# Widening the pre-normalised first FFN block group from four output tiles to six, with its weight packing, PSUM banks and step schedule

A Trainium2 kernel in Tile, reviewed for correctness before it was run.

## The reference

~~~python
import jax, jax.numpy as jnp
from jax import lax
import numpy as np
D_MODEL = 2048
BATCH = 1
SEQ = 256
DEPTH = 1
DEC_BATCH = 8
DEC_SEQ = 4
PAST_LEN = 2048
PAGE_SIZE = 128
CONV_DIM = D_MODEL // 2
CONV_GROUPS = 8
CONV_WIDTH = 3
SG_DIM = D_MODEL // 2
SG_GROUPS = 8
SG_HEAD = SG_DIM // SG_GROUPS
CHUNK = 128
D_FF = -(-8 * D_MODEL // (3 * 256)) * 256
N_MOD = 6
EPS = 1e-6
IN_SPLITS = (CONV_DIM, CONV_DIM, CONV_DIM, SG_DIM, SG_DIM, D_MODEL, D_MODEL)
IN_COLS = sum(IN_SPLITS)
kernel_name = "hybrid_shortconv_gmlp_decoder_step"
def _rms(x, gain):
    xf = x.astype(jnp.float32)
    y = xf * lax.rsqrt(jnp.mean(xf * xf, axis=-1, keepdims=True) + EPS)
    return (y * gain.astype(jnp.float32)).astype(x.dtype)
def _layer(x, c, conv_prefix, chunk, g_mix, g_ffn, w_ada, b_ada, w_in, w_conv, g_v, w_sg, b_sg,
           w_pa, w_pb, w_out, w_ffn_in, w_ffn_out):
    n, s, _ = x.shape
    mod = (jax.nn.silu(c) @ w_ada + b_ada).reshape(n, N_MOD, 1, D_MODEL)
    sh_m, sc_m, gt_m, sh_f, sc_f, gt_f = [mod[:, i] for i in range(N_MOD)]
    h = _rms(x, g_mix) * (1 + sc_m) + sh_m
    proj = h @ w_in
    idx = np.cumsum(IN_SPLITS)[:-1].tolist()
    b_gate, c_gate, hc, u, v, ga, gb = jnp.split(proj, idx, axis=-1)
    z = c_gate * hc
    zfull = jnp.concatenate([conv_prefix.astype(z.dtype), z], axis=1)
    conv = sum(w_conv[k] * zfull[:, k:k + s] for k in range(CONV_WIDTH))
    ya = b_gate * conv
    u = jax.nn.gelu(u)
    v = _rms(jax.nn.gelu(v), g_v)
    vg = v.reshape(n, s // chunk, chunk, SG_GROUPS, SG_HEAD)
    w_causal = jnp.tril(w_sg[:, :chunk, :chunk])
    sp = jnp.einsum('gts,bnsgc->bntgc', w_causal, vg) + b_sg[:, :chunk].T[None, None, :, :, None]
    yb = u * sp.reshape(n, s, SG_DIM)
    merged = jax.nn.sigmoid(ga) * (ya @ w_pa) + jax.nn.sigmoid(gb) * (yb @ w_pb)
    x = x + gt_m * (merged @ w_out)
    h2 = _rms(x, g_ffn) * (1 + sc_f) + sh_f
    gate, up = jnp.split(h2 @ w_ffn_in, 2, axis=-1)
    x = x + gt_f * ((jax.nn.silu(gate) * up) @ w_ffn_out)
    conv_state = zfull[:, -(CONV_WIDTH - 1):]
    v_rows = vg[:, -1]
    return x, conv_state, v_rows
def setup_inputs(seed: int = 0) -> dict:
    key = jax.random.key(seed)
    ks = jax.random.split(key, 24)
    nrm = lambda k, shape, scale: jax.random.normal(k, shape, jnp.float32) * scale
    L = DEPTH
    return {
        "x_prompt": nrm(ks[0], (BATCH, SEQ, D_MODEL), 1.0),
        "x_sample": nrm(ks[1], (DEC_BATCH, DEC_SEQ, D_MODEL), 1.0),
        "state_conv": nrm(ks[2], (L, DEC_BATCH, CONV_WIDTH - 1, CONV_DIM), 1.0),
        "c_prompt": nrm(ks[3], (BATCH, D_MODEL), 1.0),
        "c_sample": nrm(ks[4], (DEC_BATCH, D_MODEL), 1.0),
        "g_mix": 1.0 + nrm(ks[5], (L, D_MODEL), 0.02),
        "g_ffn": 1.0 + nrm(ks[6], (L, D_MODEL), 0.02),
        "w_ada": nrm(ks[7], (L, D_MODEL, N_MOD * D_MODEL), 0.5 * D_MODEL ** -0.5),
        "b_ada": nrm(ks[8], (L, N_MOD * D_MODEL), 0.02),
        "w_in": nrm(ks[9], (L, D_MODEL, IN_COLS), D_MODEL ** -0.5),
        "w_conv": nrm(ks[10], (L, CONV_WIDTH, CONV_DIM), CONV_WIDTH ** -0.5),
        "g_v": 1.0 + nrm(ks[11], (L, SG_DIM), 0.02),
        "w_sg": nrm(ks[12], (L, SG_GROUPS, CHUNK, CHUNK), CHUNK ** -0.5),
        "b_sg": 1.0 + nrm(ks[13], (L, SG_GROUPS, CHUNK), 0.02),
        "w_pa": nrm(ks[14], (L, CONV_DIM, D_MODEL), CONV_DIM ** -0.5),
        "w_pb": nrm(ks[15], (L, SG_DIM, D_MODEL), SG_DIM ** -0.5),
        "w_out": nrm(ks[16], (L, D_MODEL, D_MODEL), D_MODEL ** -0.5),
        "w_ffn_in": nrm(ks[17], (L, D_MODEL, 2 * D_FF), D_MODEL ** -0.5),
        "w_ffn_out": nrm(ks[18], (L, D_FF, D_MODEL), D_FF ** -0.5),
        "g_final": 1.0 + nrm(ks[19], (D_MODEL,), 0.02),
    }
def reference(x_prompt, x_sample, state_conv, c_prompt, c_sample, g_mix, g_ffn, w_ada, b_ada,
              w_in, w_conv, g_v, w_sg, b_sg, w_pa, w_pb, w_out, w_ffn_in, w_ffn_out, g_final):
    xp, xs = x_prompt, x_sample
    conv_p, conv_s, sgv_p, sgv_s = [], [], [], []
    for l in range(DEPTH):
        params = (g_mix[l], g_ffn[l], w_ada[l], b_ada[l], w_in[l], w_conv[l], g_v[l], w_sg[l],
                  b_sg[l], w_pa[l], w_pb[l], w_out[l], w_ffn_in[l], w_ffn_out[l])
        zero_prefix = jnp.zeros((xp.shape[0], CONV_WIDTH - 1, CONV_DIM), xp.dtype)
        xp, cp, vp = _layer(xp, c_prompt, zero_prefix, CHUNK, *params)
        xs, cs, vs = _layer(xs, c_sample, state_conv[l], xs.shape[1], *params)
        conv_p.append(cp); conv_s.append(cs); sgv_p.append(vp); sgv_s.append(vs)
    y_prompt = _rms(xp, g_final)
    y_sample = _rms(xs, g_final)
    return (y_prompt, y_sample, jnp.stack(conv_p), jnp.stack(conv_s), jnp.stack(sgv_p), jnp.stack(sgv_s))
_drawn_inputs = setup_inputs
def setup_inputs(seed=0):
    import zlib
    import numpy as np
    out = dict(_drawn_inputs(seed))
    spreads = {}
    factors = {'g_ffn': 8.0, 'g_v': 7.889, 'b_sg': 24.519, 'g_final': 8.369}
    for name, (base, spread) in spreads.items():
        noise = np.random.default_rng([zlib.crc32(name.encode()), seed]).standard_normal(out[name].shape)
        drawn = base * np.exp(spread * noise) if base else spread * noise
        out[name] = __import__('jax').numpy.asarray(drawn.astype(out[name].dtype))
    for name, factor in factors.items():
        out[name] = (out[name] * factor).astype(out[name].dtype)
    return out
~~~

## The kernel before

This version passed the check below.

Parts that the change does not touch are left out, as marked.

~~~python
from contextlib import ExitStack
import numpy as np
import concourse.bass as bass
from concourse import mybir
F32 = mybir.dt.float32
F32R = mybir.dt.float32r
ALU = mybir.AluOpType
AF = mybir.ActivationFunctionType
P = 128
D = 2048
T = 288
TP = 256
TU = T + 10
NB = 8
NS = 4
NC = 9
DFF = 5632
SLOTS = 93
RAW = 5
SEG = 4
SPB = 4
RAWX = 48
LONG = 40
TOK = 12
GK = 0.7978845608028654
GC = 0.044715
EPS = 1e-6
C_BADA, C_GMIX, C_SEL, C_SELK, C1_END = np.cumsum([0, 96, 16, 36, 18]).tolist()
C_GFFN, C_GFIN, C_WCONV, C_STATE, C_ID, C_MASK, C_MASKS, C2_END = np.cumsum(
    [0, 16, 16, 24, 128, 128, 128, 32]
).tolist()
ADA_UNITS = [
    ("aA", (16, 16, 0, 0), 1, 4),
    ("aB", (17, 17, 1, 1), 3, 2),
    ("aC", (20, 22, 4, 6), 2, 2),
    ("aE", (24, 28, 8, 12), 4, 1),
    ("a2", (32, 36, 40, 44), 4, 1),
    ("a3", (48, 52, 56, 60), 4, 1),
    ("a4", (64, 68, 72, 76), 4, 1),
    ("a5", (80, 84, 88, 92), 4, 1),
]
STREAMS = {
    "wA": (0, 1, 8),
    "wB": (1, 3, 4),
    "wC": (1, 7, 2),
    "wE": (4, 4, 4),
    "wD": (8, 8, 2),
    "pa": (0, 8, 2),
    "pb": (0, 8, 2),
    "wo": (0, 16, 1),
    "fk": (0, 4, 4),
    "fi": (0, 16, 1),
    "f0": (0, 11, 1),
    "f1": (11, 11, 1),
    "f2": (22, 11, 1),
    "f3": (33, 11, 1),
}
def decoder_kernel(tc, d):
    nc = tc.nc
    with ExitStack() as es:
        def pool(name, bufs=1, **kw):
            return es.enter_context(tc.tile_pool(name=name, bufs=bufs, **kw))
        pc = pool("const")
        pw = pool("wstream")
        pslot = pool("slots", SLOTS)
        ptmp = pool("tmp", 5)
        pps = pool("psum", 4, space=bass.MemoryType.PSUM)
        _body(tc, nc, d, pc, pw, pslot, ptmp, pps)
def _body(tc, nc, d, pc, pw, pslot, ptmp, pps):
    ids = [0]
    def nm(s):
        ids[0] += 1
        return f"{s}_{ids[0]}"
    def const(name, shape, dt=F32):
        return pc.tile(shape, dt, tag=name, name=name)
    def slot(dt=F32, shape=(P, T)):
        return pslot.tile(list(shape), dt, tag="s", name=nm("s"), padded_shape=[P, TU])
    def tmp(n=T):
        return ptmp.tile([P, n], F32, tag="t", name=nm("t"), padded_shape=[P, TU])
    def psmain():
        return pps.tile([P, 512], F32, tag="main", name=nm("pm"), bufs=4)
    def psmisc():
        return pps.tile([P, 512], F32, tag="misc", name=nm("px"), bufs=3)
    def behind(i):
        return tc.issue_after(i.ins) if i is not None else ExitStack()
    class Pinned:
        def __init__(self, eng):
# ... lines 88 to 97 left out
    V, A, G, PE, SY = Pinned(nc.vector), Pinned(nc.scalar), nc.gpsimd, nc.tensor, Pinned(nc.sync)
# ... lines 99 to 131 left out
        V.tensor_scalar(cs[:, :, :NC], ctt, 0.5, None, ALU.mult)
    mod = const("mod", [P, 96, NC])
    gm1 = const("gm1", [P, 16, NC])
    gm2 = const("gm2", [P, 16, NC])
    zout = const("zout", [P, 8, 18])
    class SquareSum:
        def __init__(self):
            self.acc, self.last = None, None
        def add_parts(self, a, cuts):
            V.tensor_tensor(self.acc, self.acc, self.last, ALU.add)
            q = self.last = tmp()
            def square(i):
                A.activation(q[:, cuts[i] : cuts[i + 1]], a[:, cuts[i] : cuts[i + 1]], AF.Square)
            return square
        def add(self, a):
            q = tmp() if self.last is not None else ptmp.tile([P, T], F32, tag="acc", name=nm("acc"), bufs=1)
            A.activation(q, a, AF.Square)
            if self.last is not None:
                if self.acc is None:
                    self.acc = self.last
                else:
                    V.tensor_tensor(self.acc, self.acc, self.last, ALU.add)
            self.last = q
    TB = (0, 128, T - P)
    def token_rstd3(ss, n, fill=None):
        r = ptmp.tile([P, 3], F32, tag="r", name=nm("r"), bufs=2)
        if fill:
            e = ptmp.tile([P, 3], F32, tag="e", name=nm("e"), bufs=2)
        sums = []
        if not fill:
            V.tensor_tensor(ss.acc, ss.acc, ss.last, ALU.add)
        for a in (ss.acc, ss.last) if fill else (ss.acc,):
            ps = psmisc()
            for c, t0 in enumerate(TB):
                i = chained(PE.matmul, ps[:, c : c + 1], a[:, t0 : t0 + P], ones[:, 0:1], start=True, stop=True)
            sums.append(ps)
            if fill:
                warm(fill[len(sums) - 1], i)
        if fill:
            V.tensor_scalar(e, sums[0][:, :3], 1.0 / n, EPS, ALU.mult, ALU.add)
            V.scalar_tensor_tensor(r, sums[1][:, :3], 1.0 / n, e, ALU.mult, ALU.add)
        else:
            V.tensor_scalar(r, sums[0][:, :3], 1.0 / n, EPS, ALU.mult, ALU.add)
        G.tensor_tensor(r, r, mhalf, ALU.pow)
        return r
    def rstd_bcast(r):
        ps = psmisc()
        for c, t0 in enumerate(TB):
            S["bc"] = PE.matmul(
                ps[:, t0 : t0 + P], r[:, c : c + 1].to_broadcast([P, P]), ident, start=True, stop=True
            )
        return ps[:, :T]
    def sam(ap):
        return ap.rearrange("p (b s) -> p b s", s=NS)
    def bc4(ap):
        return ap.unsqueeze(2).to_broadcast([P, NB, NS])
    def turn(t, n=T):
        return t[:, :n].rearrange("p (a b) -> p b a", a=2)
    def halves(t, n=T):
        return t[:, :n].rearrange("p (a b) -> p a b", a=2)
    def parity(t, n=T):
        return t[:, :n].rearrange("p (b a) -> p a b", a=2)
    def upper(a, n=T):
        hi = slot(F32R, (P, n))
        A.copy(halves(hi, n), parity(a, n))
        return hi
    def lower(a, hi, n=T):
        lo = slot(F32R, (P, n))
        V.tensor_tensor(halves(lo, n), parity(a, n), halves(hi.bitcast(F32), n), ALU.subtract)
        return lo
    def split(a, n=T):
        hi = upper(a, n)
        return hi, lower(a, hi, n)
# ... lines 205 to 215 left out
    def warm(n, after=None):
        ps = psmisc()
        with behind(after):
            for _ in range(n):
                PE.matmul(ps[:, :P], ones, ones, start=True, stop=True)
    def scaled(k, gm, columns):
# ... lines 222 to 225 left out
        G.memset(a[:, T + NC :], 0.0)
        return split(a, TU)
    class Modulate:
        def __init__(self, k, gm, sh0, rb, out):
# ... lines 230 to 242 left out
    def modulate(ks, get, gm, sh0, out):
# ... lines 244 to 256 left out
        for i in range(n + 2):
            if i < n:
                ts[i] = get(ks[i])
            if 1 <= i <= n:
                affine(ks[i - 1], ts.pop(i - 1))
            if i >= 2:
                finish_(ks[i - 2])
# ... lines 264 to 280 left out
    class Ada(Step):
# ... lines 282 to 286 left out
        def load(self):
            self.ks = 2 if self.fb[0] == self.fb[1] else 1
            if self.apart:
                self.raw = [slot(shape=(P, 256)) for _ in range(8)]
# ... lines 291 to 294 left out
            self.raw = pw.tile([P, n], F32, tag="raw", name=nm("raw"), bufs=RAW, padded_shape=[P, 2048])
            SY.dma_start(self.raw, d[self.name][self.blk])
        def split(self):
            pass
        def run(self):
            w, ks = self.nq * 128, self.ks
            if self.blk == 0:
                Ada.cur[self.name] = pps.tile([P, 512], F32, tag="ada", name=nm("ada"), bufs=1)
            acc = Ada.cur[self.name]
            for k, h in [(k, h) for k in range(self.nk // ks) for h in range(1 + self.apart)]:
                for j in range(4):
# ... lines 306 to 308 left out
                    with behind(S.get("pe")):
                        self.last = in_order(
                            PE.matmul(
                                acc[32 * j : 32 * j + 32, c],
                                cs[:, kt, :],
                                self.raw[2 * j + h] if self.apart else self.raw[:, o : o + w],
                                start=(kt < ks),
                                stop=(kt >= 16 - ks),
# ... lines 317 to 325 left out
        def out(self):
            w = self.nq * 128
            self.ev = ptmp.tile([P, 512], F32, tag="ev", name=nm("ev"), bufs=1)
            A.copy(self.ev[:, :w], Ada.cur[self.name][:, :w])
        def fin(self, pe=lambda op, *args, **kw: op(*args, **kw)):
            w, ks, ev = self.nq * 128, self.ks, self.ev
            ps = psmisc()
            if ks == 1:
                for q in range(self.nq):
                    pe(PE.transpose, ps[:, 128 * q : 128 * q + 128], ev[:, 128 * q : 128 * q + 128], ident)
                ng, pv = 4, ps[:, :w].rearrange("p (q j i) -> p q j i", j=4, i=32)[:, :, :, :NC]
            else:
                c = 2 * NC
                for q in range(self.nq):
# ... lines 340 to 349 left out
    class Blk(Step):
        def __init__(self, name, idx, rhs, sink, n=T):
# ... lines 352 to 355 left out
            self.segs = [(s, min(n, s + self.per)) for s in range(0, n, self.per)]
            self.his, self.parts, self.then = [], [], {}
            self.cuts = self.mate = self.wide = None
            self.apart = False
        def load(self, at=0, n=None):
            size = self.nk * self.nm * 128
            if self.apart:
# ... lines 363 to 365 left out
                return
            if self.mate is not None:
                self.raw = self.mate.both[:, size:]
            elif at == 0:
                self.both = pw.tile([P, self.wide or size], F32, tag="raw", name=nm("raw"), bufs=RAW, padded_shape=[P, 2048])
                self.raw = self.both[:, :size]
            a, b = at * 128, (size if n is None else (at + n) * 128)
            SY.dma_start(self.raw[:, a:b], d[self.name][self.idx][:, a:b])
        def high_pool(self):
            self.high(G.tensor_copy)
        def high(self, copy=A.copy):
            s, e = self.segs[len(self.his)]
            hi = pw.tile([P, (e - s) * 128], F32R, tag="hi", name=nm("hi"), bufs=SPB, padded_shape=[P, SEG * 128])
# ... lines 379 to 385 left out
        def low(self):
            i = len(self.parts) // self.per
            (s, e), hi = self.segs[i], self.his[i]
            lo = pw.tile([P, (e - s) * 128], F32R, tag="lo", name=nm("lo"), bufs=SPB, padded_shape=[P, SEG * 128])
            for a, b, raw in self.spans(s, e):
                V.tensor_tensor(lo[:, a:b], raw, hi[:, a:b].bitcast(F32), ALU.subtract)
            for i in range(e - s):
                self.parts.append((hi[:, i * 128 : i * 128 + 128], lo[:, i * 128 : i * 128 + 128]))
        def split(self):
            while len(self.his) < len(self.segs):
                self.high()
                self.low()
        def sinks(self, j, ps):
            self.sink(self.idx * self.nm + j, ps)
            for f in self.then.get(j, ()):
                f()
        def run(self):
            cuts = self.cuts or [0, self.nk]
            acc = {}
            for a, b, j in [(a, b, j) for a, b in zip(cuts, cuts[1:]) for j in range(self.nm)]:
                ps = acc[j] if a else acc.setdefault(j, psmain())
                for k in range(a, b):
                    wh, wl = self.parts[j * self.nk + k]
# ... lines 409 to 411 left out
                        PE.matmul(ps[:, : self.n], wh, ah, start=first, stop=False)
                    PE.matmul(ps[:, : self.n], wh, al, start=False, stop=False)
                    self.last = in_order(PE.matmul(ps[:, : self.n], wl, ah, start=False, stop=last))
                if b == self.nk:
                    self.sinks(j, ps)
    class FirstBlk(Blk):
        def run(self):
            ah, al = (turn(t, self.n) for t in self.rhs(0))
            cuts = [0] + list(range(2, self.nm + 1))
            for a, b in zip(cuts, cuts[1:]):
                pss = [psmain() for _ in range(a, b)]
                for n in range(3):
                    for i, ps in enumerate(pss):
                        wh, wl = self.parts[a + i]
                        w, r = ((wh, ah), (wl, ah), (wh, al))[n]
                        with behind(S.get("pe")):
                            self.last = in_order(
                                PE.matmul(ps[:, : self.n], w, r, start=n == 0, stop=n == 2)
                            )
                for i, ps in enumerate(pss):
                    self.sinks(a + i, ps)
    class KBlk(Blk):
        def run(self):
            if self.idx == 0:
                S["kps"] = [psmain() if j else psmisc() for j in range(self.nm)]
            nb = 16 // self.nk
            for k in range(self.nk):
                ah, al = (turn(t, TU) for t in self.rhs(self.idx * self.nk + k))
                first, last = self.idx + k == 0, self.idx == nb - 1 and k == self.nk - 1
                for j in range(self.nm):
                    ps = S["kps"][j]
                    wh, wl = self.parts[k * self.nm + j]
                    PE.matmul(ps[:, :TU], wh, ah, start=first, stop=False)
                    PE.matmul(ps[:, :TU], wh, al, start=False, stop=False)
                    self.last = PE.matmul(ps[:, :TU], wl, ah, start=False, stop=last)
                    for f in self.then.get((k, j), ()):
                        f()
            if self.idx == nb - 1:
                for j, ps in enumerate(S.pop("kps")):
                    self.sink(j, ps)
    class Do(Step):
        def __init__(self, f):
            self.f = f
        def load(self):
            pass
        split = load
        def run(self):
            self.f()
    units = {u[0]: u for u in ADA_UNITS}
    def ada(name):
        u = units[name]
        return [Ada(u, b) for b in range(16 // u[3])]
    S = {"strict": True}
    def square(k, eng):
        q = sq[k] = slot()
        if eng is A:
            A.activation(q, x[:, k, :], AF.Square)
        else:
            G.tensor_tensor(q, x[:, k, :], x[:, k, :], ALU.mult)
    def sums1():
        ps = S["sq"] = psmisc()
        with behind(S["pe"]):
            for k in range(16):
                j = k % 4
                i = PE.matmul(
                    ps[32 * j : 32 * j + 32, :T],
                    ones[:, :32],
                    sq.pop(k),
                    start=(k < 4),
                    stop=(k >= 12),
# ... lines 482 to 488 left out
    def rstd1():
        q = S["sqo"]
        r = S["r1"] = ptmp.tile([P, 3], F32, tag="r", name=nm("r"), bufs=2)
        ps = psmisc()
        with behind(S["pe"]):
            for c, t0 in enumerate(TB):
# ... lines 495 to 498 left out
    def norm1():
        with behind(S["pe"]):
            ps = rstd_bcast(S["r1"])
        in_order(S["bc"])
        S["rb1"] = ptmp.tile([P, T], F32, tag="rb", name=nm("rb"), bufs=1)
# ... lines 504 to 520 left out
    def later():
        S["rbl"] = ptmp.tile([P, T], F32, tag="acc", name=nm("acc"), bufs=1)
# ... lines 523 to 525 left out
    def rescale(m0, m1, rb="rb1", pace=None):
        def f():
            if pace is not None:
                with behind(S["aff"]):
                    S["aff"] = G.tensor_copy(tick, part[pace][:, 0:1])
            for m in range(m0, m1):
# ... lines 532 to 534 left out
                G.tensor_tensor(sam(a[:, TP:T]), sam(a[:, TP:T]), bc4(a[:, T + 1 : T + NC]), ALU.add)
        return Do(f)
    xe, sq = {}, {}
    h1 = {}
# ... lines 539 to 551 left out
    def norms_ahead(k0, k1):
        return Do(lambda: ahead.update({k: later_norm(k) for k in range(k0, k1)}))
    def norm_h1(k):
        return ahead.pop(k) if k in ahead else later_norm(k)
    def mk_h1(k0, k1):
        return Do(lambda: modulate(range(k0, k1), norm_h1, gm1, 0, h1))
    part = {}
    def sinkA(m, ps):
# ... lines 560 to 591 left out
    def mix_conv(j):
# ... lines 593 to 597 left out
        zs = ptmp.tile([P, NB, 6], F32, tag="zs", name=nm("zs"), bufs=2)
# ... lines 599 to 610 left out
        V.tensor_tensor(o, o, b, ALU.mult)
        ya[j] = split(o)
        if j == 7:
            G.dma_start(d["o_z"], zout)
    def v_stats():
        r = S["rv"] = token_rstd3(S["accv"], 4096)
        V.tensor_scalar(r, r, 0.5, None, ALU.mult)
        S["gv"] = []
# ... lines 619 to 622 left out
    def v_transpose(i):
        def f():
            rv = S["rv"]
            for tb, t0 in enumerate(TB):
                ps = psmisc()
                for q in range(2):
                    a = part[32 + 2 * i + q]
# ... lines 630 to 641 left out
            for k in (32 + 2 * i, 33 + 2 * i):
                part.pop(k)
        return f
    def sg_load():
# ... lines 646 to 659 left out
    def spatial(i):
        def f():
            w, b = wsg.pop(i)
            pss = []
            for q in range(2):
                ps = psmisc()
                sl = slice(128 * q, 128 * q + 128)
                chained(PE.matmul, ps[:, 0:128], vn[0, i][:, sl], w[:, q, :], start=True, stop=True)
# ... lines 668 to 672 left out
            for tb in range(3):
                vn.pop((tb, i))
        def gate(g, q, b, ps):
            t = tmp()
# ... lines 677 to 685 left out
            V.scalar_tensor_tensor(t, t, 0.5, u2[g], ALU.mult, ALU.mult)
            yb[g] = split(t)
            part.pop(24 + g)
        return f
    m1, mg = {}, {}
    def sink_pa(m, ps):
        a = part.pop(40 + m)
        V.scalar_tensor_tensor(a, a, 1.0, ps[:, :T], ALU.add, ALU.mult)
        m1[m] = a
    def sink_pb(m, ps):
        b = part.pop(56 + m)
        V.scalar_tensor_tensor(b, b, 1.0, ps[:, :T], ALU.add, ALU.mult)
        a = m1.pop(m)
        V.tensor_tensor(a, a, b, ALU.add)
        mg[m] = split(a)
    def half_gt():
        V.tensor_scalar(mod[:, 32:48, :], mod[:, 32:48, :], 0.5, None, ALU.mult)
    def sink_wo(m, ps):
        residual(m, ps, 32)
        if m == 0:
            S["acc2"] = SquareSum()
        S["acc2"].add(x[:, m, :])
        if m == 8:
            V.scalar_tensor_tensor(
                gm2, mod[:, 64:80, :], 1.0, gffn.unsqueeze(2).to_broadcast([P, 16, NC]), ALU.add, ALU.mult
            )
        for k in range(2 * m - 16, 2 * m - 14) if m >= 8 else ():
            xg[k] = scaled(k, gm2, lambda t: G.tensor_copy(t, mod[:, 48 + k, :]))
    h2, xg = {}, {}
    def rstd2():
        S["pe"] = fk[0].last
        S["r2"] = token_rstd3(S["acc2"], D)
        S["pe"] = None
    def norm2():
        with behind(fk[0].last):
            ps = rstd_bcast(S["r2"])
        S["rb2"] = ptmp.tile([P, T], F32, tag="rb", name=nm("rb"), bufs=1)
        A.copy(S["rb2"], ps)
    def mk_h2(k0, k1):
        def f():
            modulate(range(k0, k1), lambda k: normed(k, S["rb2"]), gm2, 48, h2)
        return Do(f)
    act = {}
    def sink_fi(i, ps):
        f, up = i // 2, i % 2
        if not up:
            S["gate"] = ps
            return
        pg = S.pop("gate")
        t = tmp()
        A.activation(t, pg[:, :T], AF.Tanh, scale=0.5)
        V.scalar_tensor_tensor(t, t, 1.0, pg[:, :T], ALU.add, ALU.mult)
        V.scalar_tensor_tensor(t, t, 0.5, ps[:, :T], ALU.mult, ALU.mult)
        act[f] = split(t)
    def sink_fk(i, ps):
        w = ptmp.tile([P, NC], F32, tag="w9", name=nm("w9"), bufs=2)
        A.copy(w, ps[:, T : T + NC])
        t = slot()
        V.tensor_tensor(t, ps[:, :T], S["rb2"], ALU.mult)
        V.tensor_scalar(t[:, :TP], t[:, :TP], w[:, 0:1], None, ALU.add)
        V.tensor_tensor(sam(t[:, TP:]), sam(t[:, TP:]), bc4(w[:, 1:]), ALU.add)
        sink_fi(i, t)
    def sink_fo(q):
        def last(m, ps):
# ... lines 750 to 771 left out
    def finish():
        ss, n = S["acc3"], TOK
        r = ptmp.tile([P, 3], F32, tag="r", name=nm("r"), bufs=2)
        e = ptmp.tile([P, 3], F32, tag="e", name=nm("e"), bufs=2)
        ps = psmisc()
        def sums(a, o):
            for c, t0 in enumerate(TB):
                chained(PE.matmul, ps[:, o + c : o + c + 1], a[:, t0 : t0 + P], ones[:, 0:1], start=True, stop=True)
        def bank(g, t):
            if g < 2:
                return psmain()
            return psmisc() if t else pps.tile([P, 512], F32, tag="ada", name=nm("ada"), bufs=1)
        banks = {}
        def turns(jobs):
            for q, t in jobs:
                if q % 4 == 0:
                    banks[q // 4, t] = bank(q // 4, t)
                pt = banks[q // 4, t]
                chained(PE.transpose, pt[:, 128 * (q % 4) : 128 * (q % 4) + 128], x[:, q, 128 * t : 128 * t + 128], ident)
        jobs = [(4 * g + i, t) for g in range(n // 4) for t in range(2) for i in range(4)]
        S["strict"] = True
        sums(ss.acc, 0)
        turns(jobs[:4])
        V.tensor_scalar(e, ps[:, :3], 1.0 / D, EPS, ALU.mult, ALU.add)
        sums(ss.last, 4)
        turns(jobs[4:])
        V.scalar_tensor_tensor(r, ps[:, 4:7], 1.0 / D, e, ALU.mult, ALU.add)
        G.tensor_tensor(r, r, mhalf, ALU.pow)
        px = psmisc()
        for c, t0 in enumerate(TB):
            chained(PE.matmul, px[:, t0 : t0 + P], r[:, c : c + 1].to_broadcast([P, P]), ident, start=True, stop=True)
        rb = px[:, :T]
        outs = [pw.tile([P, 2048], F32, tag="raw", name=nm("raw"), bufs=RAW, padded_shape=[P, 2048]) for _ in range(2)]
# ... lines 805 to 844 left out
    def weave(main, side, a, b):
        out, n = [], len(side)
        done = 0
        for i, s in enumerate(main):
            out.append(s)
            want = n if i >= b else max(0, (i - a + 1) * n // (b - a + 1))
            for v in side[done:want]:
                out += v
            done = max(done, want)
        return out
    rh1 = h1.__getitem__
    aA, aB, aC, aE = (ada(n) for n in ("aA", "aB", "aC", "aE"))
    wA = [FirstBlk("wA", 0, xe.__getitem__, sinkA, TU)]
    wA += [Blk("wA", i, xe.__getitem__, sinkA, TU) for i in range(1, RAWX // 8)]
    wA += [Blk("wA", i, rh1, sinkA) for i in range(RAWX // 8, 9)]
    wB = [Blk("wB", i, rh1, sinkB) for i in [*range(RAWX // 4, 18), *range(LONG // 4, RAWX // 4)]]
    wC = [Blk("wC", i, rh1, sinkB) for i in range(LONG // 2)]
    wB[0].cuts, wC[0].cuts = [0, 1, 2, 3], [0, 3, 7]
    wE = [Blk("wE", i, rh1, sinkC) for i in range(LONG // 4, 18)]
    for i in range(1, 7, 2):
        wA[i].wide, wA[i + 1].mate = 2048, wA[i]
    wA[7].apart = wA[8].apart = True
    mo = [Modulate(k, gm1, 0, "rb1", h1) for k in range(16)]
    def at(blk, **acts):
        for j, f in acts.items():
            blk.then.setdefault(int(j[1:]), []).extend(f)
    for b, c in zip(wA, wA[1:]):
        first = c.high_pool if c is wA[8] else c.high
        second = c.high_pool if c in wA[6:] else c.high
        at(b, j1=[first], j2=[c.low], j5=[second], j6=[c.low])
        c.defer = True
    at(wA[8], j1=[wB[0].high_pool], j2=[wB[0].low], j4=[wB[0].high], j5=[wB[0].low], j6=[wB[0].high_pool], j7=[wB[0].low])
    wA[0].defer = wB[0].defer = True
    def squares(*ks):
        return [lambda k=k, e=(G if k in (6, 7, 8, 9, 10, 12, 14, 15) else A): square(k, e) for k in ks]
    at(wA[0], j3=squares(0), j7=squares(1))
    at(wA[1], j3=squares(2), j7=squares(4))
# ... lines 882 to 884 left out
    at(wA[5], j0=[mo[0].norm], j2=[mo[0].affine], j4=[mo[0].high], j6=[mo[0].low])
    at(wA[7], j0=[aB[-1].tail], j3=[lambda: gain1(1, 4)], j4=[mo[1].affine], j6=[mo[1].high])
    at(wA[8], j0=[mo[1].low], j1=[mo[2].affine], j4=[mo[2].high], j6=[mo[2].low])
    at(wB[5], j0=[aC[-1].tail])
    for u in (aA, aB, aC):
        u[-1].defer = True
    def gain(k0, k1):
        return Do(lambda: gain1(k0, k1))
    def free():
        mo[3].affine()
# ... lines 895 to 897 left out
    def norms():
        for k in range(1, 4):
            mo[k].norm()
    steps = [Do(silu), Do(lambda: warm(10)), *aA[:2], Do(lambda: warm(1, aA[1].last)), aA[2]]
    steps += [Do(lambda: warm(2, aA[2].last)), aA[3], Do(lambda: warm(1, aA[3].last)), Do(aA[3].tail), Do(early0)]
    steps += [Do(lambda: warm(5, aA[3].last))] + wA[:4] + aB[:2] + [Do(sums1), wA[4]] + aB[2:4] + [Do(norm1), wA[5]]
    steps += aB[4:6] + [wA[6], Do(norms)] + aB[6:] + wA[7:] + [Do(free), *wB[:2]]
    steps += aC[:2] + [wB[2], Do(later), rescale(LONG, RAWX, "rbl"), rescale(0, 10, "rbl")] + aC[2:4] + wB[3:4] + [norms_ahead(4, 8)] + aC[4:6] + wB[4:5] + aC[6:] + [wB[5], gain(4, 8)]
    steps += [mk_h1(4, 5), wB[6], mk_h1(5, 6), mk_h1(6, 7), wB[7], mk_h1(7, 8)]
    paced = [[b] + ([rescale(2 * i + 10, 2 * i + 12, pace=2 * i)] if 2 * i + 12 <= LONG else []) for i, b in enumerate(wC)]
    for v in weave(paced, [[u] for u in visits(aE, 4, gain(8, 16))], 2, 15)[:-4]:
        steps += v
    steps += [wC[16], wC[17], mk_h1(8, 9), wC[18], mk_h1(9, 10), wC[19], mk_h1(10, 11)]
    for i in range(8):
        steps += [wE[i]] + ([mk_h1(11 + i, 12 + i)] if i < 5 else [])
    steps.append(Do(lambda: [setattr(e, a, None) for e in (V, A, SY) for a in ("on", "last")]))
    def wD(m0, m1):
        return [Blk("wD", i, rh1, sinkD) for i in range(m0 // 2, m1 // 2)]
    d0 = wD(32, 40)
    d0[0].cuts = [0, 6, 8]
# ... lines 918 to 920 left out
    d0 += wD(40, 72)
    d0 += [Blk("pa", i, ya.__getitem__, sink_pa) for i in range(8)]
    d0 += [Blk("pb", i, yb.__getitem__, sink_pb) for i in range(8)]
    wo = [Blk("wo", i, mg.__getitem__, sink_wo) for i in range(16)]
    a2, a3, a4 = ada("a2"), ada("a3"), ada("a4")
    def late(unit):
        unit[-1].tail = unit[-1].out
        return [Do(lambda: unit[-1].fin(chained))]
    def eight(blks):
        for b in blks[1:5]:
            b.apart = True
        return blks
    beside = {20: [Do(sg_load)]}
    for i, v in enumerate(visits(a2, 4) + visits(a3, 4)):
        beside[5 * i + 2] = v
    beside[42], beside[47], beside[57] = [], eight(a4[:8]), eight(a4[8:])
    for i in range(4):
        beside[5 * i + 7].append(Do(v_transpose(i)))
        beside[5 * i + 27].append(Do(spatial(i)))
    beside[7][:0] = [Do(v_stats)]
    beside[22][:0] = late(a2) + [Do(half_gt)]
    beside[42][:0] = late(a3)
    for i, s in enumerate(d0 + wo):
        if s is wo[0]:
            steps.append(Do(lambda: S.update(strict=False, pe=None)))
        steps += [s] + beside.pop(i, [])
    def ffin(q):
        fi = [Blk("fi", i - 4, h2.__getitem__, lambda j, ps: sink_fi(j + 4, ps)) for i in range(max(4, 22 * q), 22 * q + 22)]
        return fi
    def ffout(q):
        return [Blk(f"f{q}", i, act.__getitem__, sink_fo(q)) for i in range(16)]
    fk = [KBlk("fk", i, xg.__getitem__, sink_fk) for i in range(4)]
    fk[0].defer = fk[1].defer = True
    fk[0].then = {(1, 1): [rstd2], (2, 2): [norm2]}
    steps += [Do(fk[0].split), fk[0], Do(lambda: fk[1].split()), mk_h2(0, 6), fk[1], mk_h2(6, 11), fk[2], mk_h2(11, 16), fk[3]]
    a5 = ada("a5")
    steps += weave(ffin(0), [eight(a5[:8]), eight(a5[8:])], 0, 17)
    for q in range(3):
        nxt = ffin(q + 1)
        steps += nxt[:2] + ffout(q) + nxt[2:]
    steps += ffout(3) + [Do(finish)]
    AHEAD = RAW
    n = len(steps)
    stream = [s for s in steps if not isinstance(s, Do)]
    pos = {id(s): i for i, s in enumerate(stream)}
    loads, held = [], []
    order = list(stream)
    for s in [s for s in stream if isinstance(s, Ada) and s.apart]:
        i = order.index(s)
        order.remove(s)
        order.insert(i - 6 + s.blk % 8, s)
    for s in order:
        if isinstance(s, Ada) and s not in aA and not s.apart:
            held.append(s)
        else:
            loads.append(s)
            loads += held
            held = []
    A.dma_start(ct, d["c"])
# ... lines 980 to 985 left out
    pieces = {wA[1]: (1, 6), wA[2]: (6, 11), wA[3]: (11, 16)}
    blks = [s for s in stream if isinstance(s, Blk)]
    nxt, cur = 0, 0
    for s in steps:
        if isinstance(s, Do):
            s.run()
            continue
        i = pos[id(s)]
        if i + AHEAD < len(stream):
            nx = loads[i + AHEAD]
            nx.load()
            if nx in pieces:
                load_x(*pieces[nx])
            if nx is wA[3]:
                SY.dma_start(ident, d["cpack2"][:, C_ID : C_ID + P])
            if nx is wC[1]:
                load_consts()
        while (
            nxt < len(blks)
            and blks[nxt].raw is not None
            and nxt <= cur + 1
            and not (blks[nxt].defer and blks[nxt] is not s)
        ):
            blks[nxt].split()
            nxt += 1
        s.run()
        if isinstance(s, Blk):
            cur += 1
def _pack(w, k0, nk, nmt):
    c = w.shape[1]
    b = w[k0 * P : (k0 + nk) * P].reshape(nk, P, c // (nmt * P), nmt, P)
    return np.ascontiguousarray(b.transpose(2, 1, 3, 0, 4)).reshape(c // (nmt * P), P, nmt * nk * P)
def _feat(v):
    return np.ascontiguousarray(v.reshape(-1, P).T)
def kernel(**inputs):
    import concourse.bacc as _bacc
    import concourse.tile as _tile
    from concourse.bass_utils import run_bass_kernel_spmd as _run
    a = {k: np.asarray(v) for k, v in inputs.items()}
    arr = {}
    xall = np.concatenate([a["x_prompt"][0], a["x_sample"].reshape(NB * NS, D)], 0)
    arr["x"] = np.ascontiguousarray(xall.reshape(T, 16, P).transpose(2, 1, 0))
    call = np.concatenate([a["c_prompt"], a["c_sample"]], 0)
    arr["c"] = np.ascontiguousarray(call.reshape(NC, 16, P).transpose(2, 1, 0))
    wsg = a["w_sg"][0]
    tt = np.arange(P)
# ... lines 1032 to 1037 left out
    for j in range(4):
        for i in range(NC):
            sel[32 * j + i, NC * j + i] = 1
            selk[32 * j + i, NC * (j // 2) + i] = 1
    arr["cpack1"] = np.ascontiguousarray(np.concatenate([_feat(a["b_ada"][0]), _feat(a["g_mix"][0]), sel, selk], 1))
    arr["cpack2"] = np.ascontiguousarray(
        np.concatenate(
            [
                _feat(a["g_ffn"][0]),
                _feat(a["g_final"]),
                a["w_conv"][0].reshape(3, 8, P).transpose(2, 1, 0).reshape(P, 24),
                a["state_conv"][0].reshape(NB, 2, 8, P).transpose(3, 2, 0, 1).reshape(P, 128),
                np.eye(P, dtype=np.float32),
                mask,
# ... lines 1052 to 1055 left out
    )
    arr["gv"] = np.ascontiguousarray(np.broadcast_to(a["g_v"][0][None], (P, 1024)))
    arr["bsg"] = np.ascontiguousarray(np.broadcast_to(a["b_sg"][0].reshape(1, 1024), (P, 1024)))
    arr["wsg"] = np.ascontiguousarray(wsg.transpose(2, 0, 1)).reshape(P, 1024)
    ws4 = wsg[:, :NS, :NS].transpose(2, 0, 1)
    arr["wsgs"] = np.ascontiguousarray(np.tile(ws4, (NB, 1, NB))).reshape(32, 256)
    wada = a["w_ada"][0]
    for name, fb, nq, nk in ADA_UNITS:
        w = nq * P
        cols = [wada[:, f * P : f * P + w].reshape(16, P, w) for f in fb]
        if fb[0] == fb[1]:
            s = np.stack([c[j % 2 :: 2] for j, c in enumerate(cols)], 2)
            nk //= 2
        else:
            s = np.stack(cols, 2)
        nb = s.shape[0] // nk
        s = s.reshape(nb, nk, P, 4 * w).transpose(0, 2, 1, 3)
        arr[name] = np.ascontiguousarray(s).reshape(nb, P, nk * 4 * w)
    src = {
        "wA": a["w_in"][0],
        "wB": a["w_in"][0],
        "wC": a["w_in"][0],
        "wE": a["w_in"][0],
        "wD": a["w_in"][0],
        "pa": a["w_pa"][0],
        "pb": a["w_pb"][0],
        "wo": a["w_out"][0],
    }
    wfi = a["w_ffn_in"][0].reshape(D, 2, DFF // P, P)
    src["fi"] = np.ascontiguousarray(wfi.transpose(0, 2, 1, 3)).reshape(D, 2 * DFF)
    for q in range(4):
        src[f"f{q}"] = a["w_ffn_out"][0]
    fk = src["fi"][:, : 4 * P].reshape(4, 4, P, 4 * P).transpose(0, 2, 1, 3)
    arr["fk"] = np.ascontiguousarray(fk).reshape(4, P, 16 * P)
    src["fi"] = src["fi"][:, 4 * P :]
    for name, (k0, nk, nmt) in STREAMS.items():
        if name != "fk":
            arr[name] = _pack(src[name], k0, nk, nmt)
    outs = {"o_y": (P, 16 - TOK, T), "o_t": (P, TOK // 2, 512), "o_s": (P, TOK * 32), "o_z": (P, 8, 18), "o_vp": (P, 1024), "o_vs": (32, 1024)}
    nc = _bacc.Bacc("TRN2", target_bir_lowering=False, num_devices=1)
    d = {}
    for k, v in arr.items():
        d[k] = nc.dram_tensor(f"in_{k}", v.shape, mybir.dt.from_np(v.dtype), kind="ExternalInput").ap()
    for k, s in outs.items():
        d[k] = nc.dram_tensor(k, s, F32, kind="ExternalOutput").ap()
    with _tile.TileContext(nc) as tc:
        decoder_kernel(tc, d)
    res = _run(nc, [{f"in_{k}": v for k, v in arr.items()}], core_ids=[0]).results[0]
    y = np.empty((T, 16, P), np.float32)
    y[:, TOK:] = res["o_y"].reshape(P, 16 - TOK, T).transpose(2, 1, 0)
    y[:TP, :TOK] = res["o_t"].reshape(P, TOK // 4, 2, 4, P).transpose(2, 0, 1, 3, 4).reshape(TP, TOK, P)
    y[TP:, :TOK] = res["o_s"].reshape(P, TOK, T - TP).transpose(2, 1, 0)
    y = y.reshape(T, D)
    z = res["o_z"].reshape(P, 8, 18).transpose(2, 1, 0).reshape(18, 1024)
    return (
        np.ascontiguousarray(y[:TP]).reshape(1, TP, D),
        np.ascontiguousarray(y[TP:]).reshape(NB, NS, D),
        np.ascontiguousarray(z[:2]).reshape(1, 1, 2, 1024),
        np.ascontiguousarray(z[2:]).reshape(1, NB, 2, 1024),
        np.ascontiguousarray(res["o_vp"]).reshape(1, 1, P, 8, P),
        np.ascontiguousarray(res["o_vs"]).reshape(1, NB, NS, 8, P),
    )
~~~

## The change

The `fk` stream runs the first FFN-in columns on un-normalised `xg`, so that the tensor engine has work while the second RMS norm and `h2` are being made. The change widens that stream from four output tiles to six and cuts it into eight blocks of two k-tiles each. Six accumulators need six banks, so `KBlk` borrows the idle `ada` bank and two `misc` banks, and the token sums and the rstd broadcast share the last `misc` bank. The `fi` stream and the host packing give up two more column tiles to match.

~~~diff
--- before.py
+++ after.py
@@ -47,9 +47,9 @@
     "wD": (8, 8, 2),
     "pa": (0, 8, 2),
     "pb": (0, 8, 2),
     "wo": (0, 16, 1),
-    "fk": (0, 4, 4),
+    "fk": (0, 2, 6),
     "fi": (0, 16, 1),
     "f0": (0, 11, 1),
     "f1": (11, 11, 1),
     "f2": (22, 11, 1),
@@ -152,17 +152,17 @@
                 else:
                     V.tensor_tensor(self.acc, self.acc, self.last, ALU.add)
             self.last = q
     TB = (0, 128, T - P)
-    def token_rstd3(ss, n, fill=None):
+    def token_rstd3(ss, n, fill=None, bank=None):
         r = ptmp.tile([P, 3], F32, tag="r", name=nm("r"), bufs=2)
         if fill:
             e = ptmp.tile([P, 3], F32, tag="e", name=nm("e"), bufs=2)
         sums = []
         if not fill:
             V.tensor_tensor(ss.acc, ss.acc, ss.last, ALU.add)
         for a in (ss.acc, ss.last) if fill else (ss.acc,):
-            ps = psmisc()
+            ps = psmisc() if bank is None else bank
             for c, t0 in enumerate(TB):
                 i = chained(PE.matmul, ps[:, c : c + 1], a[:, t0 : t0 + P], ones[:, 0:1], start=True, stop=True)
             sums.append(ps)
             if fill:
@@ -173,10 +173,10 @@
         else:
             V.tensor_scalar(r, sums[0][:, :3], 1.0 / n, EPS, ALU.mult, ALU.add)
         G.tensor_tensor(r, r, mhalf, ALU.pow)
         return r
-    def rstd_bcast(r):
-        ps = psmisc()
+    def rstd_bcast(r, ps=None):
+        ps = psmisc() if ps is None else ps
         for c, t0 in enumerate(TB):
             S["bc"] = PE.matmul(
                 ps[:, t0 : t0 + P], r[:, c : c + 1].to_broadcast([P, P]), ident, start=True, stop=True
             )
@@ -432,9 +432,10 @@
                     self.sinks(a + i, ps)
     class KBlk(Blk):
         def run(self):
             if self.idx == 0:
-                S["kps"] = [psmain() if j else psmisc() for j in range(self.nm)]
+                ada = pps.tile([P, 512], F32, tag="ada", name=nm("ada"), bufs=1)
+                S["kps"] = [ada, psmisc(), psmisc()] + [psmain() for _ in range(3)]
             nb = 16 // self.nk
             for k in range(self.nk):
                 ah, al = (turn(t, TU) for t in self.rhs(self.idx * self.nk + k))
                 first, last = self.idx + k == 0, self.idx == nb - 1 and k == self.nk - 1
@@ -713,13 +714,14 @@
             xg[k] = scaled(k, gm2, lambda t: G.tensor_copy(t, mod[:, 48 + k, :]))
     h2, xg = {}, {}
     def rstd2():
         S["pe"] = fk[0].last
-        S["r2"] = token_rstd3(S["acc2"], D)
+        S["bank"] = psmisc()
+        S["r2"] = token_rstd3(S["acc2"], D, bank=S["bank"][:, T : T + 3])
         S["pe"] = None
     def norm2():
         with behind(fk[0].last):
-            ps = rstd_bcast(S["r2"])
+            ps = rstd_bcast(S["r2"], S.pop("bank"))
         S["rb2"] = ptmp.tile([P, T], F32, tag="rb", name=nm("rb"), bufs=1)
         A.copy(S["rb2"], ps)
     def mk_h2(k0, k1):
         def f():
@@ -944,16 +946,17 @@
         if s is wo[0]:
             steps.append(Do(lambda: S.update(strict=False, pe=None)))
         steps += [s] + beside.pop(i, [])
     def ffin(q):
-        fi = [Blk("fi", i - 4, h2.__getitem__, lambda j, ps: sink_fi(j + 4, ps)) for i in range(max(4, 22 * q), 22 * q + 22)]
+        fi = [Blk("fi", i - 6, h2.__getitem__, lambda j, ps: sink_fi(j + 6, ps)) for i in range(max(6, 22 * q), 22 * q + 22)]
         return fi
     def ffout(q):
         return [Blk(f"f{q}", i, act.__getitem__, sink_fo(q)) for i in range(16)]
-    fk = [KBlk("fk", i, xg.__getitem__, sink_fk) for i in range(4)]
+    fk = [KBlk("fk", i, xg.__getitem__, sink_fk) for i in range(8)]
     fk[0].defer = fk[1].defer = True
-    fk[0].then = {(1, 1): [rstd2], (2, 2): [norm2]}
-    steps += [Do(fk[0].split), fk[0], Do(lambda: fk[1].split()), mk_h2(0, 6), fk[1], mk_h2(6, 11), fk[2], mk_h2(11, 16), fk[3]]
+    fk[0].then = {(1, 0): [rstd2], (1, 4): [norm2]}
+    steps += [Do(fk[0].split), fk[0], Do(lambda: fk[1].split()), mk_h2(0, 3), fk[1], mk_h2(3, 6), fk[2], mk_h2(6, 9), fk[3]]
+    steps += [mk_h2(9, 12), fk[4], mk_h2(12, 14), fk[5], mk_h2(14, 16), fk[6], fk[7]]
     a5 = ada("a5")
     steps += weave(ffin(0), [eight(a5[:8]), eight(a5[8:])], 0, 17)
     for q in range(3):
         nxt = ffin(q + 1)
@@ -1084,11 +1087,11 @@
     wfi = a["w_ffn_in"][0].reshape(D, 2, DFF // P, P)
     src["fi"] = np.ascontiguousarray(wfi.transpose(0, 2, 1, 3)).reshape(D, 2 * DFF)
     for q in range(4):
         src[f"f{q}"] = a["w_ffn_out"][0]
-    fk = src["fi"][:, : 4 * P].reshape(4, 4, P, 4 * P).transpose(0, 2, 1, 3)
-    arr["fk"] = np.ascontiguousarray(fk).reshape(4, P, 16 * P)
-    src["fi"] = src["fi"][:, 4 * P :]
+    fk = src["fi"][:, : 6 * P].reshape(8, 2, P, 6 * P).transpose(0, 2, 1, 3)
+    arr["fk"] = np.ascontiguousarray(fk).reshape(8, P, 12 * P)
+    src["fi"] = src["fi"][:, 6 * P :]
     for name, (k0, nk, nmt) in STREAMS.items():
         if name != "fk":
             arr[name] = _pack(src[name], k0, nk, nmt)
     outs = {"o_y": (P, 16 - TOK, T), "o_t": (P, TOK // 2, 512), "o_s": (P, TOK * 32), "o_z": (P, 8, 18), "o_vp": (P, 1024), "o_vs": (32, 1024)}
~~~

## The check

The check is the build for the chip, then a run in the instruction-level simulator with its race detector on. The run must end, and the outputs must be finite and agree with the reference within bounds. The ways it can end:

A. it passes
B. a data race: two accesses to the same memory (SBUF, PSUM or DRAM) that nothing orders, a PSUM bank conflict among them
C. a semaphore race: a wait that different increments can meet, or an increment or clear that is not ordered with a wait and can change what the wait sees
D. deadlock or hang: instructions wait on each other for ever, whether the build finds the cycle, the simulator stops, or the run times out
E. NaN or inf turns up in an output or on the way
F. wrong values: finite, but they differ from the reference by more than the check allows
G. a read of memory that was never written or still holds another tile's data, or an access out of bounds
H. the build refuses the kernel: no space, an operand or instruction that the hardware rules do not allow, or a check of the builder such as low-precision accumulation
I. the chip stops the program with an error

## The review, before the run

**Schedule after `fk` (least trusted place).** `ffin(0)` now builds `range(max(6, 0), 22)`, which is 16 blocks where it used to build 18. Its caller is unchanged: `weave(ffin(0), [eight(a5[:8]), eight(a5[8:])], 0, 17)`.

Inside `weave`, `want = n if i >= b else max(0, (i - a + 1) * n // (b - a + 1))`, with n = 2, a = 0 and b = 17.
- With 18 blocks, i = 8 gives 18 // 18 = 1, and i = 17 reaches `i >= b` and gives 2. Both halves of `a5` were emitted.
- With 16 blocks, the last i is 15, which gives 32 // 18 = 1. The loop ends with `done` = 1, and `return out` appends no remainder.

So `eight(a5[8:])` is evaluated as an argument but never enters `steps`. Blocks 8 to 15 of `a5` are neither loaded nor run, and neither is the last block's evacuation and `fin`.

Unit `a5` has `fb` (80, 84, 88, 92) and produces `mod[:, 80:96, :]`, the FFN output gate gt_f. No visible code writes those columns otherwise: `half_gt` covers 32:48, and the other units cover 0:80.

The output stage needs gt_f for `x + gt_f * (...)`. By analogy with `residual(m, ps, 32)`, the elided body of `sink_fo` must read `mod` from 80. `mod` is a `const` tile with its own tag, so no earlier tile owns those bytes. They hold the simulator's NaN fill, which enters `x`, then the final sums, and then both y outputs. Nothing raises a Python error, because the dropped blocks leave no key to look up.

**`ada` bank.** There is one buffer. `a4` is copied out during the `wo` steps, then `kps[0]` takes the bank, then `a5[0]`, then `finish`. Each takes it after the last reader or writer of the one before, so there is no cycle. The `a5` accumulation is left unfinished, but that tile is still released after its last matmul.

**`misc` and `main` banks.** `kps` takes two of three `misc`, and `S["bank"]` is the third. No other `psmisc` user lies between `rstd2` and the sinks. `kps` takes three of four `main`, and all are read by `sink_fk` before the `fi` blocks need more than one. The total of 4 + 3 + 1 is eight banks.

**Shared norm bank.** The sums go to columns 288..290 and the broadcast to 0..287. By the Trainium skill's PSUM page, a starting matmul clears the bank's written bits, not its data. The broadcast also depends on `r`, which is computed after the sums are read. Safe.

**Callbacks.** Keys (1, 0) and (1, 4) exist with nk = 2 and nm = 6. `fk[0].last` is set before each callback.

**Packing.** `reshape(8, 2, P, 6 * P).transpose(0, 2, 1, 3)` puts tile (k, j) at column (6k + j)·128, matching `parts[k * self.nm + j]`. `rhs(self.idx * self.nk + k)` covers 0..15. The remaining `fi` has 82 tiles, and `i - 6` with `j + 6` restores the index. Six outputs make three gate/up pairs.

**Weight buffers.** A block is 12 tiles and 1536 columns, inside the 2048-column raw tile. At four tiles per segment it needs three `hi` and three `lo` buffers of four, less than before.

**Slots.** `xg` (32) plus `h2` (32) plus a few temporaries fits 93. Later, `h2` plus four apart `a5` blocks (32) plus the growing `act` also fits.

**h2 order.** The `mk_h2` ranges 0–3, 3–6, 6–9, 9–12, 12–14 and 14–16 cover all 16 tiles before `fi`.

**Kind of failure.** The cause is a read of never-written columns. Because the simulator fills such memory with NaN and does not refuse the read, the likely symptom is a NaN check. A direct report of an uninitialised read is the main alternative.

Chances: A 3%, B 1%, C 1%, D 4%, E 53%, F 3%, G 32%, H 2%, I 1%.

Forecast: E

## The result

The version read memory that it had not written, or went out of bounds.

~~~text
RuntimeError: Attempt to read data for sbuf tensor mod_89 (id: 17) accessed memory that's uninitialized
~~~

## The repair

A later version passed the same check. Against the failing version:

~~~diff
--- before.py
+++ after.py
@@ -951,19 +951,19 @@
         return fi
     def ffout(q):
         return [Blk(f"f{q}", i, act.__getitem__, sink_fo(q)) for i in range(16)]
     fk = [KBlk("fk", i, xg.__getitem__, sink_fk) for i in range(8)]
     fk[0].defer = fk[1].defer = True
     fk[0].then = {(1, 0): [rstd2], (1, 4): [norm2]}
     steps += [Do(fk[0].split), fk[0], Do(lambda: fk[1].split()), mk_h2(0, 3), fk[1], mk_h2(3, 6), fk[2], mk_h2(6, 9), fk[3]]
     steps += [mk_h2(9, 12), fk[4], mk_h2(12, 14), fk[5], mk_h2(14, 16), fk[6], fk[7]]
     a5 = ada("a5")
-    steps += weave(ffin(0), [eight(a5[:8]), eight(a5[8:])], 0, 17)
+    steps += weave(ffin(0), [eight(a5[:8]), eight(a5[8:])], 0, 15)
     for q in range(3):
         nxt = ffin(q + 1)
         steps += nxt[:2] + ffout(q) + nxt[2:]
     steps += ffout(3) + [Do(finish)]
     AHEAD = RAW
     n = len(steps)
     stream = [s for s in steps if not isinstance(s, Do)]
     pos = {id(s): i for i, s in enumerate(stream)}
     loads, held = [], []
~~~

## Why

**Cause.** The change shortens one list and leaves a constant that was fitted to its old length. `ffin(0)` used to build `range(max(4, 22 * q), 22 * q + 22)`, which is 18 blocks for q = 0. It now starts from `max(6, 22 * q)`, which gives 16. The caller still reads `weave(ffin(0), [eight(a5[:8]), eight(a5[8:])], 0, 17)`.

`weave` releases side work by `want = n if i >= b else max(0, (i - a + 1) * n // (b - a + 1))`, here with n = 2, a = 0, b = 17.
- 18 blocks: i = 8 gives 9·2 // 18 = 1, and i = 17 meets `i >= b` and gives 2. Both halves of `a5` go out.
- 16 blocks: i = 8 again gives 1, but the last index is 15, which gives 16·2 // 18 = 1. The loop ends with `done` at 1, and `return out` adds no remainder.

The second half, `eight(a5[8:])`, therefore never enters `steps`. `stream` and `loads` are built from `steps`, so those eight blocks are neither loaded nor run. With them goes the last block of the unit, which by the pattern of `aB[-1].tail` and `late` is the one whose end evacuates and finishes the accumulator.

**From there to the message.** The table gives `a5` the feature blocks (80, 84, 88, 92) with `nq` 4, so the unit covers `mod` columns 80 to 95, the reference's `gt_f`. The other units cover 0 to 79. `mod` is a `const` tile with its own tag, and nothing else that is shown fills those columns. When an instruction reads them, the simulator stops: "Attempt to read data for sbuf tensor mod_89 (id: 17) accessed memory that's uninitialized".

**The repair.** It changes one argument, 17 to 15. Now i = 7 gives 8·2 // 16 = 1, and i = 15 meets `i >= b` and gives 2, so both halves are emitted and `mod` is completed. This is a cure and not a silencing of the check: the missing matmuls run again, and the version passed the same check.

Every line that the change itself touched stays as it was. The `fk` packing, the six banks in `KBlk`, the shared norm bank, the new `then` keys and the `mk_h2` ranges have nothing to do with this failure.

**Not settled.** The message names neither the column nor the reading instruction. The body of `sink_fo` and the end of the `Ada` run are left out of the listing, so that the read is the output-stage gate is inferred from the reference and the unit table.

## On a chip

It would do harm on a chip as well, by the code: the matmuls that complete the output gate are never issued, so `mod` columns 80 to 95 would hold whatever that SBUF had before. The y outputs would then be wrong; what the stale bytes would be, nothing shown says, and no chip run is shown.

## The review in hindsight

The review found the cause exactly: 16 blocks against `b` = 17, `want` ending at 1, `eight(a5[8:])` dropped and `mod[:, 80:96, :]` unwritten. It then chose E with 53% and left G at 32%.

The step that went wrong is the last one: "Because the simulator fills such memory with NaN and does not refuse the read, the likely symptom is a NaN check." That the read would go through was assumed, and no line of code or page supports it. The message shows that the simulator refuses such a read, and the earliest event in the chain is the read of `mod` itself, before a value can reach `x` or an output. By its own account ("a read of never-written columns"), the review had described letter G.

Its clearances of the banks, the shared norm bank, the packing and the `h2` order agree with the later version, which keeps those lines and passed.

## What to carry to other kernels

When a change alters the length of a list, look for every constant that encoded the old length, above all end indices passed to interleaving helpers. Run such a helper by hand at its last index and check that all side work has been emitted; one that returns without emitting the remainder or asserting that there is none can drop work silently. For a tile filled in pieces by several units, add up the columns that the scheduled units write and compare them with those that are read. If a gap remains, the simulator may stop at the read of unwritten memory, as it did here, before any NaN reaches an output.
